# A change to a kernel

A Trainium2 kernel in Tile. Each change is traced through the code before it is run; then its result is given, and at the end why.

## The inputs

From the reference program:

~~~python
D_MODEL = 1024
BATCH = 1
SEQ = 1024
DEPTH = 1
D_CONV_BR = D_MODEL
CONV_A_WIDTH = 3
SSM_EXPAND = 2
D_SSM = SSM_EXPAND * D_MODEL
SSM_HEAD_DIM = 64
SSM_HEADS = D_SSM // SSM_HEAD_DIM
SSM_GROUPS = 4
HEADS_PER_GROUP = SSM_HEADS // SSM_GROUPS
SSM_STATE = 128
SSM_CONV_WIDTH = 4
SSM_CHUNK = 128
D_XBC = D_SSM + 2 * SSM_GROUPS * SSM_STATE
SPLIT_SIZES = (
    D_CONV_BR,
    D_CONV_BR,
    D_CONV_BR,
    D_CONV_BR,
    D_SSM,
    D_XBC,
    SSM_HEADS,
    D_MODEL,
    D_MODEL,
)
N_IN = sum(SPLIT_SIZES)
DEEPNORM_ALPHA = (2 * DEPTH) ** 0.25
DEEPNORM_BETA = (8 * DEPTH) ** -0.25
LN_EPS = 1e-5
RMS_EPS = 1e-5
DT_MIN = 1e-3
DT_MAX = 1e-1
A_INIT_MIN = 1.0
A_INIT_MAX = 16.0
kernel_name = "hybrid_shortconv_ssd_gated_merge_deepnorm"
_drawn_inputs = setup_inputs
def setup_inputs(seed: int = 0) -> dict:
    key = jax.random.key(seed)
    ks = jax.random.split(key, 20)
    f32 = jnp.float32
    nrm = lambda k, shape, s: jax.random.normal(k, shape, f32) * s
    x = jax.random.normal(ks[0], (BATCH, SEQ, D_MODEL), f32)
    ln_in_g = 1.0 + nrm(ks[1], (D_MODEL,), 0.02)
    ln_in_b = nrm(ks[2], (D_MODEL,), 0.02)
    w_in = nrm(ks[3], (DEPTH, D_MODEL, N_IN), D_MODEL ** -0.5)
    conv_a_w = nrm(ks[4], (DEPTH, CONV_A_WIDTH, D_CONV_BR), CONV_A_WIDTH ** -0.5)
    w_a_out = nrm(ks[5], (DEPTH, D_CONV_BR, D_MODEL), DEEPNORM_BETA * D_CONV_BR ** -0.5)
    conv_s_w = nrm(ks[6], (DEPTH, SSM_CONV_WIDTH, D_XBC), SSM_CONV_WIDTH ** -0.5)
    conv_s_b = nrm(ks[7], (DEPTH, D_XBC), 0.01)
    u = jax.random.uniform(ks[8], (DEPTH, SSM_HEADS), f32)
    dt0 = jnp.exp(u * (math.log(DT_MAX) - math.log(DT_MIN)) + math.log(DT_MIN))
    dt_bias = dt0 + jnp.log(-jnp.expm1(-dt0))
    a_log = jnp.log(jax.random.uniform(ks[9], (DEPTH, SSM_HEADS), f32, A_INIT_MIN, A_INIT_MAX))
    d_skip = 1.0 + nrm(ks[10], (DEPTH, SSM_HEADS), 0.1)
    norm_s_g = 1.0 + nrm(ks[11], (DEPTH, D_SSM), 0.02)
    w_s_out = nrm(ks[12], (DEPTH, D_SSM, D_MODEL), DEEPNORM_BETA * D_SSM ** -0.5)
    w_o = nrm(ks[13], (DEPTH, D_MODEL, D_MODEL), DEEPNORM_BETA * D_MODEL ** -0.5)
    ln_g = 1.0 + nrm(ks[14], (DEPTH, D_MODEL), 0.02)
    ln_b = nrm(ks[15], (DEPTH, D_MODEL), 0.02)
    return {"x": x, "ln_in_g": ln_in_g, "ln_in_b": ln_in_b, "w_in": w_in,
            "conv_a_w": conv_a_w, "w_a_out": w_a_out, "conv_s_w": conv_s_w, "conv_s_b": conv_s_b,
            "dt_bias": dt_bias, "a_log": a_log, "d_skip": d_skip, "norm_s_g": norm_s_g,
            "w_s_out": w_s_out, "w_o": w_o, "ln_g": ln_g, "ln_b": ln_b}
def setup_inputs(seed=0):
    import zlib
    import numpy as np
    out = dict(_drawn_inputs(seed))
    spreads = {}
    factors = {'conv_s_b': 8.0, 'd_skip': 4.519, 'norm_s_g': 8.0, 'ln_g': 2.878, 'ln_b': 2.865}
    for name, (base, spread) in spreads.items():
        noise = np.random.default_rng([zlib.crc32(name.encode()), seed]).standard_normal(out[name].shape)
        drawn = base * np.exp(spread * noise) if base else spread * noise
        out[name] = __import__('jax').numpy.asarray(drawn.astype(out[name].dtype))
    for name, factor in factors.items():
        out[name] = (out[name] * factor).astype(out[name].dtype)
    return out
~~~

## The kernel

This version passes the check below. Parts that the changes do not touch are left out, as marked.

~~~python
from contextlib import ExitStack
import concourse.bass as bass
import concourse.tile as tile
from concourse import mybir
from concourse._compat import with_exitstack
F32 = mybir.dt.float32
F32R = mybir.dt.float32r
AF = mybir.ActivationFunctionType
ALU = mybir.AluOpType
PSUM = bass.MemoryType.PSUM
P = 128
L = 1024
D = 1024
KT = D // P
HALF = 512
NCH = 8
H = 32
G = 4
HD = 64
HG = 4
ALPHA = 2.0 ** 0.25
EPS = 1e-5
T_U, T_B, T_C, T_ZA, T_ZS, T_X, T_BM, T_CM, T_GA, T_GS = 0, 8, 16, 24, 32, 48, 64, 68, 72, 80
C_CW, C_CB, C_CA, C_LG, C_LB, C_NG, C_D = 0, 96, 120, 144, 152, 160, 176
@with_exitstack
def trunk_kernel(ctx: ExitStack, tc: tile.TileContext, x, w_in, w_dt, w_a, w_s, w_o, par, con,
                 dt_bias, a_log, ln_in_g, ln_in_b, ln_g, ln_b, out):
    nc = tc.nc
# ... lines 29 to 35 stand in the diff
    ecum_d = tc.dram_tile([H, L], F32, name="ecum_d")
    ssq_d = [tc.dram_tile([1, L], F32, name=f"ssq_d{g}") for g in range(G)]
    rst_d = [tc.dram_tile([1, L], F32, name=f"rst_d{g}") for g in range(G)]
    cst = ctx.enter_context(tc.tile_pool(name="cst", bufs=1))
    con_t = cst.tile([P, 512], F32, name="con_t")
    ident, upper, slow, ones = (con_t[:, i * P:(i + 1) * P] for i in range(4))
    par_t = cst.tile([P, 192], F32, name="par_t")
    def pc(col):
        return par_t[:, col:col + 1]
    eps_t = cst.tile([P, 1], F32, name="eps_t")
    V.memset(eps_t, EPS)
    mv_t = cst.tile([P, NCH, 2], F32, name="mv_t")
    rs_t = cst.tile([P, NCH], F32, name="rs_t")
    nb_t = cst.tile([P, NCH], F32, name="nb_t")
# ... lines 50 to 53 left out
    def rsqrt(pool, r, v, n, tag):
        ve = pool.tile([P, n], F32, tag=tag + "a", name=tag + "a")
        q = pool.tile([P, n], F32, tag=tag + "b", name=tag + "b")
        S.activation(q, v, AF.Sqrt, bias=eps_t, scale=1.0)
        V.tensor_scalar(ve, v, EPS, -0.5, ALU.add, ALU.mult)
        V.reciprocal(r, q)
        if n == 1:
            V.scalar_tensor_tensor(q, r, ve, r, ALU.mult, ALU.mult)
        else:
            V.tensor_tensor(q, r, r, ALU.mult)
            V.tensor_tensor(q, q, ve, ALU.mult)
        V.scalar_tensor_tensor(r, q, 1.5, r, ALU.add, ALU.mult)
    def finish_stats(pool, st, mv, rs, nb, tag):
        V.bn_aggr(mv, st)
        rsqrt(pool, rs, mv[:, 1:2], 1, tag)
        V.scalar_tensor_tensor(nb, mv[:, 0:1], -1.0, rs, ALU.mult, ALU.mult)
    def sub_split(lo, full, hi, eng):
        return eng.tensor_tensor(lo, full, hi.bitcast(F32), ALU.subtract)
# ... lines 72 to 74 left out
    def pin(keep):
        traced, new = nc.cur_bb.bb.instructions, []
        for ins in reversed(traced):
            if ins is seen[0]:
                break
            new.append(ins)
        seen[0] = traced[-1]
        for ins in reversed(new if keep else []):
            if ins.engine in behind:
                tc.add_manual_dep(ins, behind[ins.engine].name,
                                  mybir.DependencyInfo(mybir.DependencyClass.NoSync, mybir.DependencyReason.DATA),
                                  reason="pin")
            behind[ins.engine] = ins
    hp = tc.alloc_tile_pool(name="hp", bufs=1, side="right", reuse_waits="tile")
    ap = ctx.enter_context(tc.tile_pool(name="A", bufs=1, reuse_waits="tile"))
    pa = ctx.enter_context(tc.tile_pool(name="PA", bufs=1, space=PSUM, reuse_waits="tile"))
    est = tc.alloc_tile_pool(name="E", bufs=1, reuse_waits="tile")
    def unit(i, name):
# ... lines 93 to 100 stand in the diff
        return ap.tile([P, HALF], F32, tag="raw", name=name, bufs=8)
    def bank(tag, name):
        return pa.tile([P, HALF], F32, tag=tag, name=name, bufs={"U": 2, "yy": 2}.get(tag, 1))
    B = {}
    PLACE = {"t2": 0, "t1": 1, "t3": 2, "t4": 3}
    def b_unit(n, k):
        i = 4 * k + PLACE[n] if n in PLACE else 16 + 4 * ("b11", "b21", "b22").index(n) + k
        B[n, k] = unit(i, f"{n}_{k}")
# ... lines 109 to 118 stand in the diff
        return ("cv", T_X + 2 * i, T_X + 2 * i + 1)
    def zp(i):
        return ("zs", T_ZS + 2 * i, T_ZS + 2 * i + 1)
    conv_pairs = [(("uc", T_U + i, T_C + i), ("bz", T_B + i, T_ZA + i)) for i in range(KT)]
    gates = [("ga", T_GA + 2 * i, T_GA + 2 * i + 1) for i in range(4)]
    gates += [("gs", T_GS + 2 * i, T_GS + 2 * i + 1) for i in range(4)]
    EARLY = 3
    pairs = [zp(0), zp(1), gates[0], ("cv", T_BM, T_CM), xp(0), xp(1)]
    group_at = {0: len(pairs) - 1}
    for g in range(1, G):
        pairs += [("cv", T_BM + g, T_CM + g), *conv_pairs[2 * g - 2], xp(2 * g), zp(2 * g), *conv_pairs[2 * g - 1],
                  xp(2 * g + 1), zp(2 * g + 1)]
        group_at[g] = len(pairs) - 1
    pairs += [gates[1], *conv_pairs[6], gates[2], gates[3], *conv_pairs[7], gates[4], gates[5], gates[6], gates[7]]
    NP = len(pairs)
    assert NP == 44
    items = [("p", p, j) for p in range(EARLY) for j in (1, 2)]
    items += [("p", p, j) for j in (3, 6, 5, 7, 4) for p in range(EARLY)]
    late = None
    for p in range(EARLY, NP):
        items += [("p", p, 1)] + ([late] if late else []) + [("p", p, j) for j in (2, 6, 5, 7, 4)]
# ... lines 140 to 146 stand in the diff
        if n >= len(items) or items[n][:2] in raws or items[n] in raws:
            return
        kind, i, j = items[n]
        if kind == "p":
            blocks = {}
            for w in ("a11", "a12", "a21", "a22"):
                k0 = (int(w[2]) - 1) * HALF
                r = est.tile([P, HALF], F32, name=f"e{i}_{w}") if i < 2 else rawt(f"raw{i}_{w}")
                SP.dma_start(r, w_in[pairs[i][int(w[1])], :, k0:k0 + HALF])
                blocks[w] = r
            raws[kind, i] = blocks
        else:
            r = rawt(f"raw_{kind}{i}_{j}")
            SP.dma_start(r, w_a[i, :, j * HALF:(j + 1) * HALF] if kind == "a" else
                         w_s[4 * i + j // 2, :, j % 2 * HALF:(j % 2 + 1) * HALF])
            raws[items[n]] = r
    def combine(p):
# ... lines 164 to 166 left out
        s1, s2 = (est.tile([P, HALF], F32, name=f"e{n}_{p}") if p < 2 and n == "s1" else
                  r["a11"] if p < 2 else ap.tile([P, HALF], F32, tag=n, name=f"{n}_{p}") for n in ("s1", "s2"))
        Gp.tensor_tensor(s1, r["a21"], r["a22"], ALU.add)
        if p < 2:
            Gp.tensor_tensor(r["a21"], r["a11"], r["a21"], ALU.subtract)
            Gp.tensor_tensor(s2, s1, r["a11"], ALU.subtract)
        else:
            Gp.tensor_tensor(s2, s1, r["a11"], ALU.subtract)
            Gp.tensor_tensor(r["a21"], r["a11"], r["a21"], ALU.subtract)
        s1s[p] = {"s1": s1, "s3": r["a21"], "s2": s2}
    def combine_last(p):
# ... lines 178 to 180 left out
        Gp.tensor_tensor(a12, a12, s1s[p]["s2"], ALU.subtract)
        s1s[p]["s4"] = a12
    def source(n):
        kind, i, j = items[n]
        if kind != "p":
            return raws[items[n]]
# ... lines 187 to 194 left out
    def prep_hi(n, eng=None):
        if n >= len(items) or n in his:
            return
        fetch(n)
        src = source(n)
        kind, i, j = items[n]
        hi = his[n] = ap.tile([P, 4, P], F32R, tag="whi", name=f"whi{kind}{i}_{j}", bufs=LA + 1)
        if eng is None:
            S.activation(flat(hi), src, AF.Copy)
        else:
            eng.tensor_copy(flat(hi), src)
    def prep_lo(n):
        if n >= len(items) or n in ops:
            return None
        kind, i, j = items[n]
        lo = ap.tile([P, 4, P], F32R, tag="wlo", name=f"wlo{kind}{i}_{j}", bufs=LA)
        ops[n] = his[n], lo
        return sub_split(flat(lo), source(n), flat(his[n]), V)
    def prep(n, eng=None):
        prep_hi(n, eng)
        return prep_lo(n)
    xs = []
    for s in range(NCH):
        xt = full_unit(s, f"x{s}")
        SP.dma_start(xt, x[s * P:(s + 1) * P, :])
        xs.append(xt)
        if s == 3:
            SP.dma_start(con_t, con)
            SP.dma_start(par_t, par)
            wdt_raw = rawt("wdt_raw")[:, :KT * H].rearrange("p (k h) -> p k h", k=KT)
            SP.dma_start(wdt_raw, w_dt)
            fetch(0)
    db_t, al_t = (cdec_t.rearrange("p h c -> p (h c)")[:, i * H:(i + 1) * H] for i in range(2))
    SP.dma_start(db_t, dt_bias.partition_broadcast(P))
    SP.dma_start(al_t, a_log.partition_broadcast(P))
    wdt = est.tile([P, KT, 2 * H], F32R, name="wdt")
    warm = rawt("warm")
    dT = [rawt("dT0"), rawt("dT1")]
# ... lines 233 to 237 left out
    def q(eng, f):
        if eng in last:
            with tc.issue_after(last[eng].ins):
# ... lines 241 to 243 left out
        last[eng] = ins
        return ins
    lst = {}
    def stats(s, i):
        if i == 0:
            lst[s] = cst.tile([P, 2, 6], F32, tag="lst", name=f"lst{s}", bufs=2)
        q(V, lambda: V.bn_stats(lst[s][:, i, :], xs[s][:, i * HALF:(i + 1) * HALF]))
        if i == 1:
            q(V, lambda: V.bn_aggr(mv_t[:, s, :], lst[s]))
    def factors(s, between=lambda: None):
        ss = slice(s, s + 2)
        ve, r0 = (cst.tile([P, 2], F32, tag=f"ln{i}", name=f"ln{i}_{s}") for i in range(2))
        r = rs_t[:, ss]
        q(S, lambda: S.activation(r0, mv_t[:, ss, 1], AF.Sqrt, bias=eps_t, scale=1.0))
        q(V, lambda: V.tensor_scalar(ve, mv_t[:, ss, 1], EPS, -0.5, ALU.add, ALU.mult))
        between()
        q(V, lambda: V.reciprocal(r, r0))
        q(V, lambda: V.tensor_tensor(r0, r, r, ALU.mult))
        q(V, lambda: V.tensor_tensor(r0, r0, ve, ALU.mult))
        q(V, lambda: V.scalar_tensor_tensor(r, r0, 1.5, r, ALU.add, ALU.mult))
        q(V, lambda: V.scalar_tensor_tensor(nb_t[:, ss], mv_t[:, ss, 0], -1.0, r, ALU.mult, ALU.mult))
    def norm(s, eng):
        xt, r, nb = xs[s], rs_t[:, s:s + 1], nb_t[:, s:s + 1]
        if eng is V:
            q(V, lambda: V.tensor_scalar(xt, xt, r, nb, ALU.mult, ALU.add))
        else:
            q(S, lambda: S.activation(xt, xt, AF.Identity, bias=nb, scale=r))
    hf = [{}, {}]
    def evac(hf_i, k, ps):
        if k % 4 not in hf[hf_i]:
            hf[hf_i][k % 4] = full_unit(8 + 2 * (k % 4) + hf_i, f"hf{hf_i}{k % 4}")
        full = hf[hf_i][k % 4][:, k // 4 * HALF:(k // 4 + 1) * HALF]
        q(S, lambda: S.activation(full, ps, AF.Identity, bias=pc(C_LB + k), scale=pc(C_LG + k)))
        name = {(0, 0): "b11", (0, 1): "b21", (1, 1): "b22"}.get((hf_i, k // 4))
        if name:
            u = b_unit(name, k % 4)
            q(V, lambda: V.tensor_copy(u[:, 0, :], full))
            q(V, lambda: sub_split(u[:, 1, :], full, u[:, 0, :], V))
# ... lines 282 to 284 left out
    trs = [bank(t, f"tr0{i}") for i, t in enumerate(("U", "cx", "yy", "yy", "U", "c4", "tr", "st"))]
# ... lines 286 to 294 left out
    Gp.tensor_copy(wdt[:, :, 0:H], wdt_raw)
    Gp.tensor_tensor(wdt[:, :, H:], wdt_raw, wdt[:, :, 0:H].bitcast(F32), ALU.subtract)
    with tc.issue_after(last[V].ins):
        last[V] = prep(0, V)
    for s in (0, 1, 3, 2):
        for k in range(KT):
            PE.transpose(trs[k][:, s % 4 * P:(s % 4 + 1) * P], xs[s][:, k * P:(k + 1) * P], ident)
    for k in range(KT):
        evac(0, k, trs[k])
# ... lines 304 to 316 left out
    def second_half():
        order = (0, 4, 1, 5, 2, 6, 3, 7)
        trs = {k: bank(("c4", "tr", "st")[i % 3], f"tr1{k}") for i, k in enumerate(order)}
        for k in order:
            for s in (4, 5, 7, 6):
                PE.transpose(trs[k][:, s % 4 * P:(s % 4 + 1) * P], xs[s][:, k * P:(k + 1) * P], ident)
            evac(1, k, trs[k])
    def quarter_sums():
        for k in range(4):
            b11, b21 = hf[0][k][:, :HALF], hf[0][k][:, HALF:]
            b12, b22 = hf[1][k][:, :HALF], hf[1][k][:, HALF:]
            tt = cv(f"t12_{k}"), cv(f"t34_{k}")
            t = {"t1": tt[0][:, :HALF], "t2": tt[0][:, HALF:], "t3": tt[1][:, :HALF], "t4": tt[1][:, HALF:]}
# ... lines 330 to 333 left out
            for n in ("t2", "t1", "t3", "t4"):
                u = b_unit(n, k)
                S.activation(u[:, 0, :], t[n], AF.Copy)
                sub_split(u[:, 1, :], t[n], u[:, 0, :], V)
    def dt_project(hf_i):
        dps = bank("c4", f"dps{hf_i}")
        steps = [(k, "b11") for k in range(4)] + ([(k, "t1") for k in range(4)] if hf_i else [])
        steps += [(k, "b22" if hf_i else "b21") for k in range(4, KT)]
        for i, (k, n) in enumerate(steps):
# ... lines 343 to 345 left out
        S.activation(dT[hf_i][:2 * H, :], dps[:2 * H, :], AF.Copy)
    w4 = []
    def dt_turn():
# ... lines 349 to 352 left out
        w4.append(cv("w4").rearrange("p (i h c) -> p i h c", i=4, h=H))
        v = w4[0][:, 0]
        S.activation(v, trd3[:, :, 0:H].rearrange("p c h -> p h c"), AF.Copy)
        V.tensor_tensor(v, v, trd3[:, :, H:].rearrange("p c h -> p h c"), ALU.add)
        V.tensor_tensor(v, v, db_t.unsqueeze(2).to_broadcast([P, H, NCH]), ALU.add)
    def dt_steps():
# ... lines 359 to 362 left out
        S.activation(e, e, AF.Exp, bias=0.0, scale=-1.0)
# ... lines 364 to 397 left out
        for i in range(2):
            rows = slice(i * 16, (i + 1) * 16)
            SP.dma_start(cum_d[rows, :].rearrange("h (c l) -> (h c) l", c=NCH), cT[:, i, :])
            SP.dma_start(ecum_d[rows, :].rearrange("h (c l) -> (h c) l", c=NCH), eT[:, i, :])
        yield
    kept, taken = {}, set()
    def take(p, o1, o2):
        kind, ta, tb = pairs[p]
        if kind == "uc":
            i = ta - T_U
            def scale():
                kept[i] = cv(f"acc{i}")
                S.activation(kept[i], o1, AF.Copy, scale=pc(C_CA + 3 * i + 2))
            def conv():
                acc = kept[i]
                for d in (1, 2):
                    V.scalar_tensor_tensor(acc[:, d:], o1[:, :L - d], pc(C_CA + 3 * i + 2 - d), acc[:, d:], ALU.mult, ALU.add)
            steps = [lambda: V.tensor_tensor(o1, o2, o1, ALU.mult), scale, conv]
        elif kind == "bz":
            i = ta - T_B
            def first():
                V.tensor_tensor(o1, o1, kept.pop(i), ALU.mult)
                S.activation(o2, o2, AF.Silu)
            steps = [first, lambda: V.tensor_tensor(o2, o2, o1, ALU.mult), lambda: SP.dma_start(ya_d[i], o2)]
        elif kind == "cv":
            o = {}
            def bias(t, r):
                j = t - T_X
                o[t] = cv(f"cv{t}")
                S.activation(o[t], r, AF.Identity, bias=pc(C_CB + j), scale=pc(C_CW + 4 * j + 3))
            def tap(t, r, d):
                c = C_CW + 4 * (t - T_X) + 3 - d
                V.scalar_tensor_tensor(o[t][:, d:], r[:, :L - d], pc(c), o[t][:, d:], ALU.mult, ALU.add)
# ... lines 431 to 434 left out
            steps = [lambda: bias(ta, o1), lambda: (tap(ta, o1, 1), bias(tb, o2)), lambda: tap(ta, o1, 2),
                     lambda: tap(ta, o1, 3), lambda: (tap(tb, o2, 1), close(ta)), lambda: tap(tb, o2, 2),
                     lambda: tap(tb, o2, 3), lambda: close(tb)]
        else:
            def gate(t, r):
                S.activation(r, r, AF.Silu if kind == "zs" else AF.Sigmoid)
                S.dma_start({"zs": lambda: zs_d[(t - T_ZS) // 4][:, (t - T_ZS) % 4, :], "ga": lambda: sga_d[t - T_GA],
                             "gs": lambda: sgs_d[t - T_GS]}[kind](), r)
            steps = [lambda: gate(ta, o1), lambda: gate(tb, o2)]
        steps[-1] = (lambda f: lambda: (f(), taken.add(p)))(steps[-1])
# ... lines 445 to 447 left out
        else:
            for d, f in enumerate(steps):
                later.setdefault(now[0] + d, []).append(f)
    later, now = {}, [0]
    sd = {}
    XT, ZS, BC, EM, YT, XD, XW, CB, BS, ST = ({} for _ in range(10))
    def srows(g, c):
        return slice(c * P, (c + 1) * P)
    def s_load(n):
        g, c = divmod(n, NCH)
        cs = srows(g, c)
        for i in range(2):
            EM[n, i] = sd["p"].tile([P, HG, P], F32, tag="em", name=f"em{n}_{i}", bufs=4)
            h0 = 8 * g + 4 * i
            SP.dma_start(EM[n, i], cum_d[h0:h0 + HG, cs].partition_broadcast(P))
        BC[n] = sd["p"].tile([P, 2, P], F32, tag="bc", name=f"bc{n}", bufs=2)
        SP.dma_start(BC[n], bc_d[g][:, :, cs])
    def s_load_x(n):
        g, c = divmod(n, NCH)
        XT[n] = sd["p"].tile([P, 4, P], F32, tag="x", name=f"xT{n}", bufs=2)
        SP.dma_start(XT[n], xg_d[g][:, :, srows(g, c)])
    def s_load_y(n):
        g, c = divmod(n, NCH)
        YT[n] = sd["p"].tile([P, 4, P], F32, tag="y", name=f"y{n}", bufs=2)
        if c > 0:
            for i in range(2):
                src = ecum_d[8 * g:8 * g + 8, srows(g, c)].rearrange("(t i) l -> i t l", i=2)[i]
                SP.dma_start(YT[n][i * HD:(i + 1) * HD], src.partition_broadcast(HD))
    def s_load_z(n):
        g, c = divmod(n, NCH)
        ZS[n] = sd["p"].tile([P, 4, P], F32, tag="z", name=f"z{n}", bufs=1)
        SP.dma_start(ZS[n], zs_d[g][:, :, srows(g, c)])
    def s_decay(n, i):
        g, c = divmod(n, NCH)
        em = EM[n, i]
        for h in range(HG):
            S.activation(em[:, h, :], em[:, h, :], AF.Relu, bias=cum_t[:, 8 * g + 4 * i + h, c:c + 1], scale=-1.0)
        for j in range(2 if i else 0):
            S.activation(EM[n, j], EM[n, j], AF.Exp, bias=0.0, scale=-1.0)
    def s_turn(n, i):
        g, c = divmod(n, NCH)
        ps = bank("tr", f"tr{n}_{i}")
# ... lines 490 to 492 left out
        if i == 0:
# ... lines 494 to 496 left out
            CB[n] = sd["p"].tile([P, P], F32, tag="cb", name=f"cb{n}", bufs=1)
            V.tensor_tensor(CB[n], ps[:, 384:512], upper, ALU.mult)
            if c < NCH - 1:
                BS[n] = sd["p"].tile([P, P], F32, tag="bs", name=f"bs{n}", bufs=2)
                S.activation(BS[n], ps[:, 256:384], AF.Copy)
        xd = sd["p"].tile([P, HG, HD], F32, tag="xd", name=f"xd{n}_{i}", bufs=2)
        V.tensor_tensor(xd, ps[:, 0:256].rearrange("p (h d) -> p h d", h=HG),
                        dt_t[:, hs, c].unsqueeze(2).to_broadcast([P, HG, HD]), ALU.mult)
        XD[n, i] = xd
    def s_mask(n):
        for i in range(2):
            V.tensor_tensor(EM[n, i], EM[n, i], CB[n].unsqueeze(1).to_broadcast([P, HG, P]), ALU.mult)
    def s_weigh(n):
        g, c = divmod(n, NCH)
        for i in range(2 if c < NCH - 1 else 0):
            hs = slice(8 * g + 4 * i, 8 * g + 4 * i + HG)
            xw = XW[n, i] = sd["p"].tile([P, HG, HD], F32, tag="xw", name=f"xw{n}_{i}", bufs=2)
            Gp.tensor_tensor(xw, XD[n, i], dte_t[:, hs, c].unsqueeze(2).to_broadcast([P, HG, HD]), ALU.mult)
    YA, YB, NS_ = {}, {}, {}
    def s_main(n):
        g, c = divmod(n, NCH)
# ... lines 518 to 528 left out
        if c < NCH - 1:
            st = bank("st", f"st{n}")
            for i in range(2):
                PE.matmul(st[:, i * 256:(i + 1) * 256], lhsT=BS[n], rhs=XW[n, i].rearrange("p h d -> p (h d)"),
                          start=True, stop=True)
            if c == 0:
                ST[g] = sd["p"].tile([P, HALF], F32, tag="S", name=f"S{g}", bufs=1)
                S.activation(ST[g], st, AF.Copy)
            else:
                s3 = ST[g].rearrange("p (h d) -> p h d", h=8)
                Gp.tensor_tensor(s3, s3, cdec_t[:, 8 * g:8 * g + 8, c].unsqueeze(2).to_broadcast([P, 8, HD]), ALU.mult)
                NS_[n] = st
    def s_state(n):
        if n in NS_:
            g = n // NCH
            V.tensor_tensor(ST[g], NS_[n], ST[g], ALU.add)
    def s_rows(n):
        g, c = divmod(n, NCH)
        y = YT[n].rearrange("p t l -> p (t l)")
        if c > 0:
            V.tensor_tensor(y, YB[n], y, ALU.mult)
            V.tensor_tensor(y, YA[n], y, ALU.add)
        else:
            S.activation(y, YA[n], AF.Copy)
    def s_gate(n):
        g, c = divmod(n, NCH)
        y = YT[n]
        for t in range(4):
            V.scalar_tensor_tensor(y[:, t, :], XT[n][:, t, :], pc(C_D + 4 * g + t), y[:, t, :], ALU.mult, ALU.add)
    def s_gate_z(n):
        V.tensor_tensor(YT[n], YT[n], ZS[n], ALU.mult)
    def s_square(n):
        S.activation(ZS[n], YT[n], AF.Square)
    def s_fold(n):
        z = ZS[n]
        Gp.tensor_tensor(z[:, 0:2, :], z[:, 0:2, :], z[:, 2:4, :], ALU.add)
        Gp.tensor_tensor(z[:, 0, :], z[:, 0, :], z[:, 1, :], ALU.add)
    def s_store(n):
        g, c = divmod(n, NCH)
        SP.dma_start(gat_d[g][:, :, srows(g, c)], YT[n])
    def s_sum(n):
        g, c = divmod(n, NCH)
        ps = bank("tr", f"trs{n}")
        PE.matmul(ps[0:1, 256:384], lhsT=ones[:, 0:1], rhs=ZS[n][:, 0, :], start=True, stop=True)
        row = sd["p"].tile([1, P], F32, tag="row", name=f"row{n}", bufs=1)
        S.activation(row, ps[0:1, 256:384], AF.Copy, scale=1.0 / 512.0)
# ... lines 575 to 577 left out
    def group_rstd(g):
        ms = cst.tile([P, NCH], F32, tag="ms", name=f"ms{g}")
        Gp.dma_start(ms, ssq_d[g].squeeze(0).rearrange("(p c) -> p c", c=NCH))
        r = cst.tile([P, NCH], F32, tag="rr", name=f"rr{g}")
        rsqrt(cst, r, ms, NCH, "rq")
        Gp.dma_start(rst_d[g].squeeze(0).rearrange("(p c) -> p c", c=NCH), r)
    NS = G * NCH
    micro = []
    def stage(*fs):
        fs = [f for f in fs if f[1] < NS]
        if fs:
            micro.append((max(f[1] for f in fs) // NCH, fs))
# ... lines 590 to 597 left out
        stage((s_main, n), (s_decay, n + 1, 0), (s_load_z, n))
        stage((s_rows, n), (s_decay, n + 1, 1), (s_load, n + 2))
        stage((s_gate, n))
        stage((s_turn, n + 1, 0), (s_gate_z, n), (s_load_y, n + 1))
        stage((s_turn, n + 1, 1), (s_square, n), (s_state, n), (s_load_x, n + 2))
        stage((s_mask, n + 1), (s_weigh, n + 1), (s_fold, n))
        stage((s_sum, n), (s_store, n))
    def start_post():
        sd["p"].release()
        xp_ = sd["x"] = tc.alloc_tile_pool(name="X", bufs=1, reuse_waits="tile")
        for k in range(KT):
# ... lines 609 to 639 stand in the diff
        return bank(("U", "cx", "yy", "tr", "U", "c4", "yy", "st")[n_bank[0] % 8], name)
    def mm3(ps, hi, lo, k, u, start, stop):
        PE.matmul(ps, lhsT=hi[:, k, :], rhs=u[:, 0, :], start=start, stop=False)
        PE.matmul(ps, lhsT=hi[:, k, :], rhs=u[:, 1, :], start=False, stop=False)
# ... lines 644 to 652 stand in the diff
                abank[hf_i] = pbank(f"p_wa{j}_{hf_i}")
            for k in range(4):
                mm3(abank[hf_i], hi, lo, k, Y["a", 4 * kh + k, hf_i], kh == 0 and k == 0, kh == 1 and k == 3)
        if kh == 1:
            banks = dict(abank)
            def gate():
                for hf_i in range(2):
# ... lines 660 to 749 stand in the diff
             (0, 4): "cx", (1, 4): "tr", (2, 4): "st"}
    def item_p(p, j, hi, lo):
        early = p < EARLY
        if j == 1:
            U[p] = bank(EBANK[p, 1] if early else "U", f"pU{p}")
            O[p] = [otile(f"oa{p}") if p != 2 else est.tile([P, L], F32, name="oa2"), None]
        if O[p][1] is None and (j == 7 or early and j == 5):
            O[p][1] = otile(f"ob{p}") if p != 2 else est.tile([P, L], F32, name="ob2")
        if j in (1, 6, 7):
            ps = U[p]
        elif early:
            ps = bank(EBANK[p, j], f"p{j}_{p}")
        elif j in (5, 3):
# ... lines 763 to 765 left out
        else:
            ps = bank("cx", f"p{j}_{p}")
        bn = PROD[j][1]
        for k in range(4):
            first = k == 0 and (early and j in (1, 2, 3, 4, 5) or j in (1, 2, 5, 4))
            u = B[bn, k]
            PE.matmul(ps, lhsT=hi[:, k, :], rhs=u[:, 0, :], start=first, stop=False, skip_group_check=True)
            PE.matmul(ps, lhsT=hi[:, k, :], rhs=u[:, 1, :], start=False, stop=False, skip_group_check=True)
            PE.matmul(ps, lhsT=lo[:, k, :], rhs=u[:, 0, :], start=False, stop=(k == 3), skip_group_check=True)
        oa, ob = O[p]
        oal, oah = oa[:, :HALF], oa[:, HALF:]
        if ob is not None:
            obl, obh = ob[:, :HALF], ob[:, HALF:]
        def add(out, psum, more):
            f = lambda: V.tensor_tensor(out, psum, more, ALU.add)
            if early:
                f()
            else:
                sums.setdefault(now[0] + 1, []).append(f)
        if j == 1:
            S.activation(oal, ps, AF.Copy)
        elif j == 2:
            add(oal, ps, oal)
        elif j == 4:
            add(obl, ps, obl)
            if early:
                take(p, *O.pop(p))
        elif early:
            if j == 3:
                S.activation(oah, ps, AF.Copy)
            elif j == 6:
                add(oah, ps, oah)
            elif j == 5:
                add(oah, ps, oah)
                S.activation(obh, ps, AF.Copy)
            else:
                add(obh, ps, obh)
                S.activation(obl, ps, AF.Copy)
        elif j == 6:
            S.activation(oah, ps, AF.Copy)
        elif j == 7:
            S.activation(obl, ps, AF.Copy)
            add(obh, C4[p], obl)
        elif j == 3:
            add(oah, ps, oah)
            sums[now[0] + 1].append(lambda: take(p, *O.pop(p)))
    sums = {}
    first_of = {}
    for n, it in enumerate(items):
        if it[0] == "p" and it[2] == 1:
            first_of[n] = it[1]
    START = 7 * EARLY
    dt_work, first_cv = None, -1
    for n, (kind, i, j) in enumerate(items):
        now[0] = n
# ... lines 821 to 834 left out
        hi, lo = ops.pop(n)
        ops[n] = None
        if kind == "p":
            item_p(i, j, hi, lo)
            if n == 2 * EARLY - 1:
                dt_project(0)
                second_half()
            if n == 3 * EARLY - 1:
                quarter_sums()
            if n == 4 * EARLY + 1:
                dt_project(1)
                dt_turn()
            if n == START - 1:
                est.release()
# ... lines 849 to 856 stand in the diff
            if next(dt_work, "done") == "done":
                dt_work = None
        for f in sums.pop(n, ()):
            f()
        for f in later.pop(n, ()):
            f()
        if kind == "p" and n >= START:
            if micro:
                if group_at[micro[0][0]] in taken:
                    for f, *a in micro.pop(0)[1]:
# ... lines 867 to 885 stand in the diff
        for k in range(KT):
            mh, ml = (M[k, s // 4][:, v, s % 4 * P:(s % 4 + 1) * P] for v in range(2))
            w = WO[k, lo // HALF]
            cols = slice(lo % HALF, lo % HALF + n)
            PE.matmul(ps, lhsT=mh, rhs=w[:, 0, cols], start=(k == 0), stop=False)
            PE.matmul(ps, lhsT=mh, rhs=w[:, 1, cols], start=False, stop=False)
            PE.matmul(ps, lhsT=ml, rhs=w[:, 0, cols], start=False, stop=(k == KT - 1))
        V.tensor_tensor(res[s][:, sl], ps, res[s][:, sl], ALU.add)
        V.bn_stats(st[s][:, i, :], res[s][:, sl])
    def norm_out(s, n):
        last_row = s == NCH - 1
        r = res[s]
        mv = cst.tile([P, 2], F32, tag="mv", name=f"mv{s}", bufs=2)
        rs, nb = (cst.tile([P, 1], F32, tag="w" + n_, name=f"{n_}{s}", bufs=2) for n_ in ("rs", "nb"))
        finish_stats(cst, st[s][:, :n, :], mv, rs, nb, "lo")
        cut = 832 if last_row else 0
        if last_row:
            V.scalar_tensor_tensor(r[:, :cut], r[:, :cut], mv[:, 0:1], lg[:, :cut], ALU.subtract, ALU.mult)
            V.scalar_tensor_tensor(r[:, :cut], r[:, :cut], rs, lb[:, :cut], ALU.mult, ALU.add)
            S.dma_start(out[s * P:(s + 1) * P, :cut], r[:, :cut])
        sl = slice(cut, D)
        S.activation(r[:, sl], r[:, sl], AF.Identity, bias=nb, scale=rs)
# ... lines 908 to 915 stand in the diff
        if s == 0:
            st[1] = cst.tile([P, 3, 6], F32, tag="st", name="st1", bufs=2)
            for i in range(2):
                for t in range(2):
                    project(t, i, i * HALF, HALF)
        elif s == NCH - 1:
            for i, (lo, n) in enumerate(((0, 512), (512, 256), (768, 256))):
                project(s, i, lo, n)
        elif s > 1:
            for i in range(2):
# ... lines 926 to 931 stand in the diff
def _layout(inputs):
    import numpy as np
    a = {k: np.asarray(v) for k, v in inputs.items()}
    w = a["w_in"][0]
    main = np.concatenate([w[:, :9216], w[:, 9248:]], axis=1)
    def tiles(m):
        k, n = m.shape
        return m.reshape(k // P, P, n // P, P).transpose(2, 1, 0, 3).reshape(n // P, P, k)
    def cols(m):
        return m.reshape(-1, P).T
    csw, caw = a["conv_s_w"][0], a["conv_a_w"][0]
    par = np.concatenate([
        csw.reshape(4, 24, P).transpose(2, 1, 0).reshape(P, 96),
        cols(a["conv_s_b"][0]),
        caw.reshape(3, KT, P).transpose(2, 1, 0).reshape(P, 24),
        cols(a["ln_in_g"]), cols(a["ln_in_b"]), cols(a["norm_s_g"][0]),
# ... lines 948 to 952 left out
    return {
        "x": a["x"][0],
        "w_in": tiles(main),
        "w_dt": w[:, 9216:9248].reshape(KT, P, H).transpose(1, 0, 2),
        "w_a": tiles(a["w_a_out"][0]),
        "w_s": a["w_s_out"][0].reshape(G, 4, P, 4, 2, P).transpose(0, 3, 2, 4, 1, 5).reshape(16, P, D),
        "w_o": a["w_o"][0].reshape(KT, P, D),
        "par": par, "con": con,
        "dt_bias": a["dt_bias"][0], "a_log": a["a_log"][0],
        "ln_in_g": a["ln_in_g"], "ln_in_b": a["ln_in_b"],
        "ln_g": a["ln_g"][0], "ln_b": a["ln_b"][0],
    }
def kernel(**inputs):
# ... lines 966 to 972 left out
    for name, a in _layout(inputs).items():
        a = _np.ascontiguousarray(a)
        arrays[f"in_{name}_dram"] = a
        args.append(nc.dram_tensor(f"in_{name}_dram", a.shape, _mybir.dt.from_np(a.dtype), kind="ExternalInput").ap())
    args.append(nc.dram_tensor("out_0_dram", (L, D), F32, kind="ExternalOutput").ap())
# ... lines 978 to 980 left out
    return r.results[0]["out_0_dram"].reshape(1, L, D)
~~~

## The check

Each version is built for the chip and then run in the instruction-level simulator with its race detector on. The run must end, and the outputs must be finite and agree with the reference within bounds. A version can fail by a data race, a semaphore race, a deadlock, NaN or inf, wrong values, a read of memory that it has not written, or a refusal by the build. The simulator fills memory that was never written with NaN and refuses most reads of bytes that still belong to an earlier tile. Tile gives a tile its slot at its first write; tiles of one tag take their slots in the order in which the code first writes them, while other ready work may be reordered; a deadlock over slots is found when the kernel is built.

## Change 1, to the kernel above

~~~diff
--- before.py
+++ after.py
@@ -29,7 +29,7 @@
     V, S, Gp, PE, SP = nc.vector, nc.scalar, nc.gpsimd, nc.tensor, nc.sync
     def dram(name, n):
         return [tc.dram_tile([P, L], F32, name=f"{name}{j}") for j in range(n)]
-    yag_d, sgs_d, sga_d, ya_d, res_d = (dram(n, KT) for n in ("yag_d", "sgs_d", "sga_d", "ya_d", "res_d"))
+    yag_d, sgs_d, sga_d, ya_d = (dram(n, KT) for n in ("yag_d", "sgs_d", "sga_d", "ya_d"))
     xg_d, gat_d, zs_d = ([tc.dram_tile([P, 4, L], F32, name=f"{n}{g}") for g in range(G)] for n in ("xg_d", "gat_d", "zs_d"))
     bc_d = [tc.dram_tile([P, 2, L], F32, name=f"bc_d{g}") for g in range(G)]
     cum_d = tc.dram_tile([H, L], F32, name="cum_d")
@@ -93,8 +93,12 @@
         return hp.tile([P, 2, HALF], F32R, tag=f"q{i}", name=name)
     def full_unit(i, name):
         return hp.tile([P, L], F32, tag=f"q{i}", name=name)
-    def otile(name):
-        return ap.tile([P, L], F32, tag="O", name=name, bufs=4)
+    n_o = [0]
+    def otile(name, i=None):
+        if i is None:
+            i = n_o[0] % 4
+            n_o[0] += 1
+        return ap.tile([P, L], F32, tag=f"O{i}", name=name)
     def cv(name):
         return ap.tile([P, L], F32, tag="cv", name=name, bufs=2)
     def rawt(name):
@@ -109,10 +113,6 @@
         return B[n, k]
     POST = [16 + k for k in range(4)] + [20 + k for k in range(4)]
     POST += [4 * k + PLACE[n] for n in ("t2", "t1", "t3", "t4") for k in range(4)] + [24 + k for k in range(4)]
-    n_post = [0]
-    def post_unit(name):
-        n_post[0] += 1
-        return unit(POST[(n_post[0] - 1) % 28], name)
     PROD = {1: ("a11", "b11"), 2: ("a12", "b21"), 3: ("s4", "b22"), 4: ("a22", "t4"),
             5: ("s1", "t1"), 6: ("s2", "t2"), 7: ("s3", "t3")}
     def xp(i):
@@ -140,7 +140,11 @@
         late = ("p", p, 3)
     items.append(late)
     items += [("a", j, kh) for j in range(KT) for kh in range(2)]
-    items += [("s", g, j) for g in range(G) for j in range(KT)]
+    WAVE = 3
+    s_order = [(g, j) for gs in ((0, 1), (2, 3)) for j in range(WAVE) for g in gs]
+    s_order += [(g, j) for j in range(WAVE, KT) for g in range(G)]
+    items += [("s", g, j) for g, j in s_order]
+    item_at = {it: n for n, it in enumerate(items)}
     LA, LF = 3, 5
     raws, s1s, ops = {}, {}, {}
     def fetch(n):
@@ -609,31 +613,44 @@
             r = xtile(k % 7, f"ya{k}")
             SP.dma_start(r, ya_d[k])
             ya_raw[k] = r
+    def turn_ya(k):
+        halves("a", k, ya_raw[k], (2 * k, 2 * k + 1), eng=Gp)
     def xtile(i, name, dt=F32, shape=(P, L)):
         return sd["x"].tile(list(shape), dt, tag=f"x{i}", name=name)
-    ya_raw, Y, acc, sga, M, WO = {}, {}, {}, {}, {}, {}
-    def halves(s, k, src, rest_later=False):
+    ya_raw, Y, sga, M, WO, sy = {}, {}, {}, {}, {}, {}
+    def post_unit(i, name):
+        return unit(POST[i], name) if i < 28 else xtile(i - 28, name, F32R, (P, 2, HALF))
+    def halves(s, k, src, places, rest_later=False, eng=None):
         parts = [src[:, hf_i * HALF:(hf_i + 1) * HALF] for hf_i in range(2)]
-        us = [post_unit(f"{s}_{k}{hf_i}") for hf_i in range(2)]
+        us = [post_unit(i, f"{s}_{k}{hf_i}") for hf_i, i in enumerate(places)]
         for hf_i in range(2):
             Y[s, k, hf_i] = us[hf_i]
             S.activation(us[hf_i][:, 0, :], parts[hf_i], AF.Copy)
         def rests():
-            for u, part in zip(us, parts):
-                sub_split(u[:, 1, :], part, u[:, 0, :], V)
+            for u, part, e in zip(us, parts, (V, eng or V)):
+                sub_split(u[:, 1, :], part, u[:, 0, :], e)
         if rest_later:
             later.setdefault(now[0] + 1, []).append(rests)
         else:
             rests()
-    def prep_y(g, k):
-        rb = otile(f"rb{g}_{k}")
-        SP.dma_start(rb, rst_d[g].squeeze(0).partition_broadcast(P))
-        y = otile(f"gt{4 * g + k}")
+    YP = list(range(16, 32)) + list(range(16))
+    GT = [("x", 4), ("x", 5), ("x", 6), ("o", 2), ("o", 3)]
+    rb_t = {}
+    def place(where, name):
+        kind, i = where
+        return xtile(i, name) if kind == "x" else otile(name, i) if kind == "o" else cv(name)
+    def prep_y(t):
+        g, k = divmod(t, 4)
+        if k == 0:
+            rb_t[g] = cv(f"rb{g}")
+            SP.dma_start(rb_t[g], rst_d[g].squeeze(0).partition_broadcast(P))
+        rb = rb_t[g]
+        y = place(GT[t % 5], f"gt{t}")
         SP.dma_start(y, gat_d[g][:, k, :])
         def work():
-            V.scalar_tensor_tensor(y, y, pc(C_NG + 4 * g + k), rb, ALU.mult, ALU.mult)
-            halves(f"y{g}", k, y, True)
-        later.setdefault(now[0] + (2 if items[now[0]][0] == "s" else 1), []).append(work)
+            V.scalar_tensor_tensor(y, y, pc(C_NG + t), rb, ALU.mult, ALU.mult)
+            halves("y", t, y, YP[2 * t:2 * t + 2], True)
+        later.setdefault(now[0] + 1, []).append(work)
     n_bank = [0]
     def pbank(name):
         n_bank[0] += 1
@@ -644,9 +661,17 @@
         PE.matmul(ps, lhsT=lo[:, k, :], rhs=u[:, 0, :], start=False, stop=stop)
     hcols = (slice(0, HALF), slice(HALF, L))
     abank = {}
+    a0, s0 = item_at["a", 0, 0], item_at["s", 0, 0]
+    y_at = {}
+    for t, i in enumerate((1, 3, 5, 6, 8, 10, 11, 13, 14, 15, 16, 17, 18, 19, 19, 20)):
+        y_at.setdefault(a0 + i, []).append(t)
+    SG = [("x", 5), ("x", 6), ("x", 4), ("c", 0), ("c", 0), ("o", 2), ("o", 3), ("o", 1)]
+    gy_at = {s0 + 5: 0, s0 + 7: 1, s0 + 9: 2}
+    for j in range(WAVE, KT):
+        gy_at[item_at["s", 1 if j == KT - 1 else 0, j]] = j
     def item_a(j, kh, hi, lo):
         if kh == 0:
-            sga[j] = otile(f"sga{j}")
+            sga[j] = otile(f"sga{j}", j % 2)
             SP.dma_start(sga[j], sga_d[j])
         for hf_i in range(2):
             if kh == 0:
@@ -660,90 +685,83 @@
                     V.tensor_tensor(sga[j][:, hcols[hf_i]], banks[hf_i], sga[j][:, hcols[hf_i]], ALU.mult)
             sums.setdefault(now[0] + 1, []).append(gate)
             later.setdefault(now[0] + 2, []).append(lambda: SP.dma_start(yag_d[j], sga[j]))
-        elif 1 <= j < 7:
-            prep_y((j - 1) // 4, (j - 1) % 4)
     gy = {}
-    def load_gy(j, names=("sg", "yg")):
-        for n in names:
-            gy[n, j] = otile(f"{n}{j}")
-            SP.dma_start(gy[n, j], {"sg": sgs_d, "yg": yag_d}[n][j])
-    def split_wo(k, hf_i, u):
-        r = rawt(f"raw_wo{k}_{hf_i}")
-        SP.dma_start(r, w_o[k, :, hcols[hf_i]])
+    def load_gy(j):
+        M[j] = place(SG[j], f"sg{j}")
+        SP.dma_start(M[j], sgs_d[j])
+        gy[j] = otile(f"yg{j}", j % 2 if j < KT - 1 else 0)
+        SP.dma_start(gy[j], yag_d[j])
+    def split_m(j, hf_i, u):
+        part = M[j][:, hcols[hf_i]]
+        M[j, hf_i] = u
+        S.activation(u[:, 0, :], part, AF.Copy)
+        sub_split(u[:, 1, :], part, u[:, 0, :], V)
+    raw_wo = {}
+    def load_wo(k, hf_i):
+        raw_wo[k, hf_i] = rawt(f"raw_wo{k}_{hf_i}")
+        SP.dma_start(raw_wo[k, hf_i], w_o[k, :, hcols[hf_i]])
+    def split_wo(k, hf_i, u, eng=None):
         WO[k, hf_i] = u
-        def work():
-            S.activation(u[:, 0, :], r, AF.Copy)
-            sub_split(u[:, 1, :], r, u[:, 0, :], V)
-        if hf_i:
-            work()
-        else:
-            later.setdefault(now[0] + 1, []).append(work)
-    norm_t = {}
+        r = raw_wo.pop((k, hf_i))
+        S.activation(u[:, 0, :], r, AF.Copy)
+        sub_split(u[:, 1, :], r, u[:, 0, :], eng or V)
+    norm_t, res = {}, {}
+    def load_norm(n, where, src):
+        t = norm_t[n] = post_unit_f(*where, n)
+        SP.dma_start(t, src.partition_broadcast(P))
+    def post_unit_f(kind, i, name):
+        return full_unit(POST[i], name) if kind == "q" else place((kind, i), name)
+    RES = [("q", 2), ("q", 3), ("o", 0), ("o", 3), ("o", 1)]
+    def load_res(s):
+        r = res[s] = post_unit_f(*RES[s % 5], f"res{s}")
+        SP.dma_start(r, x[s * P:(s + 1) * P, :])
     def residual(s):
-        if s == 0:
-            for i, (n, src) in enumerate((("ag", ln_in_g), ("ab", ln_in_b))):
-                t = norm_t[n] = full_unit(POST[20 + i], n)
-                SP.dma_start(t, src.partition_broadcast(P))
-        r = full_unit(POST[22 + s % 2], f"rs{s}")
-        SP.dma_start(r, x[s * P:(s + 1) * P, :])
-        def work():
-            if s == 0:
-                for t in norm_t.values():
-                    S.activation(t, t, AF.Copy, scale=ALPHA)
-            S.activation(r, r, AF.Identity, bias=nb_t[:, s:s + 1], scale=rs_t[:, s:s + 1])
-            Gp.tensor_tensor(r, r, norm_t["ag"], ALU.mult)
-            Gp.tensor_tensor(r, r, norm_t["ab"], ALU.add)
-            Gp.dma_start(res_d[s], r)
-        later.setdefault(now[0] + 1, []).append(work)
+        r = res[s]
+        S.activation(r, r, AF.Identity, bias=nb_t[:, s:s + 1], scale=rs_t[:, s:s + 1])
+        Gp.tensor_tensor(r, r, norm_t["ag"], ALU.mult)
+        Gp.tensor_tensor(r, r, norm_t["ab"], ALU.add)
     def item_s(g, j, hi, lo):
         if g == 0:
-            acc[j] = xtile(j, f"acc{j}") if j < 7 else cv("acc7")
-        ps = [pbank(f"p_ws{g}_{j}_{i}") for i in range(2)]
+            sy[j] = [pbank(f"p_ws{j}_{i}") for i in range(2)]
+        ps = sy[j]
         for hf_i in range(2):
             for k in range(4):
-                mm3(ps[hf_i], hi, lo, k, Y[f"y{g}", k, hf_i], k == 0, k == 3)
-        if g < 3 and j in (1, 3, 5, 7)[:4 if g < 2 else 2]:
-            y_next = 4 * g + 6 + j // 2
-            prep_y(y_next // 4, y_next % 4)
-        if g in (1, 2) and j % 2 == 0:
-            residual(4 * (g - 1) + j // 2)
-        if g == 1 and j == KT - 1:
-            load_gy(0)
-        if g == 2 and j < KT - 1:
-            load_gy(j + 1)
-        if g == 2 and j == KT - 1 or g == 3 and j < KT - 1:
-            load_gy((j + 1) % KT, ("sg",))
+                mm3(ps[hf_i], hi, lo, k, Y["y", 4 * g + k, hf_i], g == 0 and k == 0, g == G - 1 and k == 3)
         def evac():
             for hf_i in range(2):
                 sl = hcols[hf_i]
-                part = acc[j][:, sl]
-                if g == 0:
-                    S.activation(part, ps[hf_i], AF.Copy)
-                elif g < 3:
-                    V.tensor_tensor(part, ps[hf_i], part, ALU.add)
-                    if g == 2:
-                        V.tensor_tensor(part, part, gy["sg", j][:, sl], ALU.mult)
-                        V.tensor_tensor(part, part, gy["yg", j][:, sl], ALU.add)
-                else:
-                    sg = gy["sg", j][:, sl]
-                    V.tensor_tensor(sg, ps[hf_i], sg, ALU.mult)
-                    V.tensor_tensor(part, part, sg, ALU.add)
-                    u = M[j, hf_i] = post_unit(f"m{j}_{hf_i}")
-                    S.activation(u[:, 0, :], part, AF.Copy)
-                    sub_split(u[:, 1, :], part, u[:, 0, :], V)
-        if g == 3 and j == KT - 1:
-            evac()
-        else:
-            sums.setdefault(now[0] + 1, []).append(evac)
-        if g == 3:
-            if j < 4:
-                split_wo(j, 0, unit(POST[8 + j], f"wo{j}_0"))
-            if 1 <= j < 5:
-                split_wo(3 + j, 0, xtile(j - 1, f"wo{3 + j}_0", F32R, (P, 2, HALF)))
-            if j == 5:
-                for n, i, src in (("lg", 4, ln_g), ("lb", 5, ln_b)):
-                    norm_t[n] = xtile(i, n)
-                    SP.dma_start(norm_t[n], src.partition_broadcast(P))
+                V.tensor_tensor(M[j][:, sl], ps[hf_i], M[j][:, sl], ALU.mult)
+                V.tensor_tensor(M[j][:, sl], M[j][:, sl], gy[j][:, sl], ALU.add)
+                if j == KT - 1:
+                    split_m(j, hf_i, post_unit(31 if hf_i == 0 else 15, f"m{j}_{hf_i}"))
+        if g == G - 1:
+            if j == KT - 1:
+                evac()
+            else:
+                sums.setdefault(now[0] + 1, []).append(evac)
+        if j == KT - 1:
+            if g < 2:
+                for k in range(4 * g, 4 * g + 4):
+                    load_wo(k, 0)
+            else:
+                for k in range(4 * (g - 2), 4 * (g - 2) + 4):
+                    load_wo(k, 1)
+            if g == 1:
+                for k in range(4):
+                    split_m(k, 0, post_unit(16 + k, f"m{k}_0"))
+                    split_wo(k, 0, post_unit(20 + k, f"wo{k}_0"))
+            if g == 2:
+                for k in range(4):
+                    if k < 3:
+                        split_m(4 + k, 0, post_unit(24 + k, f"m{4 + k}_0"))
+                    split_wo(4 + k, 0, post_unit(27 + k, f"wo{4 + k}_0"))
+            if g == 3:
+                for n, i, src in (("ag", 0, ln_in_g), ("ab", 1, ln_in_b)):
+                    load_norm(n, ("q", i), src)
+                for t in range(2):
+                    load_res(t)
+                for k in range(4):
+                    split_wo(k, 1, post_unit(4 + k, f"wo{k}_1"))
     U, C4, O = {}, {}, {}
     EBANK = {(0, 1): "U", (1, 1): "yy", (2, 1): "yy", (0, 2): "cx", (1, 2): "U", (2, 2): "cx",
              (0, 3): "c4", (1, 3): "tr", (2, 3): "st", (0, 5): "cx", (1, 5): "tr", (2, 5): "st",
@@ -849,8 +867,15 @@
                 sd["p"] = tc.alloc_tile_pool(name="S", bufs=1, reuse_waits="tile")
         elif kind == "a":
             item_a(i, j, hi, lo)
+            if i == 0 and j == 0:
+                turn_ya(6)
+                turn_ya(7)
         else:
             item_s(i, j, hi, lo)
+        for t in y_at.get(n, ()):
+            prep_y(t)
+        if n in gy_at:
+            load_gy(gy_at[n])
         if n == START - 1:
             dt_work = dt_steps()
         if n >= START and dt_work is not None and n != first_cv:
@@ -867,19 +892,25 @@
                         f(*a)
                 if not micro:
                     start_post()
-            if i == NP - 1 and j in (2, 6, 5, 7):
+            if i == NP - 1 and j in (2, 6, 5, 7, 4, 3):
                 assert not micro
-                for k in range(2):
-                    kk = 2 * (2, 6, 5, 7).index(j) + k
-                    halves("a", kk, ya_raw[kk])
+                turn_ya((2, 6, 5, 7, 4, 3).index(j))
         pin(n >= START)
-    for k in range(KT):
-        split_wo(k, 1, unit(POST[12 + k], f"wo{k}_1"))
+    for n in norm_t.values():
+        S.activation(n, n, AF.Copy, scale=ALPHA)
+    residual(0)
+    for k in range(4, KT):
+        split_wo(k, 1, post_unit(4 + k, f"wo{k}_1"))
+    residual(1)
+    load_res(2)
+    for k, i in enumerate((12, 13, 14, 33, 34, 32)):
+        split_m(k, 1, post_unit(i, f"m{k}_1"))
+    split_m(6, 1, ap.tile([P, 2, HALF], F32R, tag="cv", name="m6_1", bufs=2))
+    load_norm("lg", ("c", 0), ln_g)
+    load_norm("lb", ("o", 2), ln_b)
+    residual(2)
     lg, lb = norm_t["lg"], norm_t["lb"]
-    res, st = {}, {}
-    def load_res(s):
-        res[s] = otile(f"res{s}")
-        SP.dma_start(res[s], res_d[s])
+    st = {}
     def project(s, i, lo, n):
         sl = slice(lo, lo + n)
         ps = pbank(f"p_wo{s}_{i}")[:, :n]
@@ -908,8 +939,6 @@
         Gp.tensor_tensor(r[:, sl], r[:, sl], lg[:, sl], ALU.mult)
         Gp.tensor_tensor(r[:, sl], r[:, sl], lb[:, sl], ALU.add)
         SP.dma_start(out[s * P:(s + 1) * P, sl], r[:, sl])
-    for s in range(3):
-        load_res(s)
     for s in range(NCH):
         if s != 1:
             st[s] = cst.tile([P, 3, 6], F32, tag="st", name=f"st{s}", bufs=2)
@@ -926,6 +955,7 @@
                 project(s, i, i * HALF, HALF)
         if s + 3 < NCH:
             load_res(s + 3)
+            residual(s + 3)
         norm_out(s, 3 if s == NCH - 1 else 2)
     sd["x"].release()
     hp.release()
~~~

### Trace

1. The hunks in order.
- `res_d` is dropped.
- `otile` moves from tag "O" (bufs=4) to tags `O0`..`O3`, one slot each; space is unchanged.
- `post_unit(i)` maps to `q{POST[i]}` for i<28, else `x{i-28}`.
- The s items are reordered: for j 0..2 groups 0,1, then 2,3; for j 3..7 groups 0..3.
- `prep_y` uses `GT`, `YP` and a `cv` tile `rb`.
- `y_at`, `gy_at`, `SG`, `RES` fix the schedule; `sga` uses O0/O1.
- `item_s` accumulates four groups in one bank pair `sy[j]`; `M`, `WO`, `res` get new places.
- `turn_ya` timing and the tail are rewritten.

2. Positions. Write Pi for post place i. There are 16 a items, so s0=a0+16. `s_order`: s0+0..5 = (0,0),(1,0),(0,1),(1,1),(0,2),(1,2); +6..11 the same with groups 2,3; j=3 at +12..15; j=7 at +28..31. `gy_at`: s0+5→0, +7→1, +9→2, +12→3, +16→4, +20→5, +24→6, +29→7.

3. Are the y halves traced before their matmuls? `prep_y(t)` at n, `work` at n+1, `rests` at n+2, both after that step's item; first safe use is n+3.
- t=3 at a0+6, needed at a0+16.
- t=7 at a0+13, ready a0+16, needed a0+17.
- t=11 at a0+17, ready a0+20, needed (2,0)=a0+22.
- t=15 at a0+20: `rests` at a0+22, needed (3,0)=a0+23. Margin zero, but met.

4. Do y places overrun live tiles? t 0..7 take P16..31, t 8..15 take P0..15, which hold the a halves (2k, 2k+1). t=8 is loaded at a0+14 but writes P0,P1 in `work` at a0+15, after the item. Those hold k=0, last read at (7,0)=a0+14. t=12 writes P8,9 at a0+19, after the last a item. P16..19 are POST entries for t3 (P8..11 t2, P12..15 t1, P16..19 t3, P20..23 t4, P24..27 b22). All B reads end at the late j=3 item, before a0. t=6,7 take x0..x3 at a0+12 and a0+14; `ya_raw` is consumed by a0.

5. `turn_ya` against B units. For the last pair the order is 1, late 3 of the previous pair, 2, 6, 5, 7, 4, 3.
- After j=2: k=0 → P0,1 = q16,17 (b11, read at j=1).
- After j=6: P2,3 (b11).
- After j=5: P4,5 (b21, read at j=2); after j=7: P6,7.
- After j=4: P8,9 (t2, read at j=6); after j=3: P10,11.
- At a0: P12..15 (t1, read at j=5).
All are dead when overwritten. `ya7` shares x0 with `ya0`; its DMA is traced in `start_post` before `turn_ya(0)` reads `ya0`, an arrangement whose lines (`xtile(k % 7, ...)`) are unchanged. It is issued once `ya0` is released after j=2. `Y["a",6]` is first needed at a0+1 (kh=1), and `turn_ya(7)` is traced at a0. `Gp` in `sub_split` touches SBUF only, and the kernel already has `Gp.tensor_tensor(wdt[:, :, H:], ...)` writing F32R.

6. The GT staging ring (x4,x5,x6,O2,O3). t=0 loads x4 at a0+1; `ya4` was consumed before a0. Reuse distance is five; t=9 (O3) at a0+15 is freed at a0+17, t=14 takes O3 at a0+19. t=15 takes x4 at a0+20 after t=10 (a0+16, freed a0+18). O2/O3 at a0+6/a0+8 follow the final pair tiles, long taken.

7. The `cv` ring, two slots. rb0 at a0+1, last read a0+7; rb1 at a0+8, last read a0+14; rb2 at a0+14; rb3 at a0+18, last read a0+21. sg3 at s0+12 and sg4 at s0+16 take both slots. `M[3]` is last read by `split_m(3,1)` in the tail, `M[4]` by `split_m(4,1)`. Then `m6_1` and `lg` take the freed slots. Bytes match: [P,2,512] F32R is 4 KiB. No third live tile.

8. `sga` on O(j%2): sga_j is loaded at a0+2j; sga_{j-2} is stored at a0+2(j-2)+1+2 = a0+2j-1, earlier in trace.

9. `gy` and `M` places.
- sg0 x5 at a0+21: t=11 freed a0+19. sg1 x6 at a0+23: t=12 freed a0+20. sg2 x4 at a0+25: t=15 freed a0+22.
- yg0 O0 at s0+5, read by evac at s0+8; yg2 O0 at s0+9. yg1 O1 at s0+7, evac s0+10; yg3 at s0+12, evac s0+16. yg2 evac s0+12; yg4 O0 at s0+16, evac s0+20; yg5 O1 at s0+20, evac s0+24; yg6 O0 at s0+24, evac s0+28.
- sg7 O1 and yg7 O0 at s0+29, both free. sg5 O2, sg6 O3 follow t=13,14.
Every load precedes its evac.

10. PSUM. `pbank` cycles U,cx,yy,tr,U,c4,yy,st. The first wave holds six consecutive banks; U and yy appear at most twice with bufs 2, and single tags once per eight. j=3 takes the seventh and eighth at s0+12; j=4 at s0+16 wraps onto j=0's, evacuated at s0+8. Each group owns a bank, `start` only at g==0,k==0. The result sg·Σ+yg equals the old (Σ₀..₂·sg+yg)+ps₃·sg.

11. The j=7 items. Y group g sits at: g0 P16..23, g1 P24..31, g2 P0..7, g3 P8..15.
- g=1 writes P16..23: group 0, finished at s0+28.
- g=2 writes P24..26 and P27..30: group 1, finished.
- g=3: m7 at P31 and P15, after its own matmuls; ag/ab P0,1; res0,1 P2,3; wo0..3_1 P4..7.
- Tail: wo4..7_1 P8..11; m0..2_1 P12..14; m3_1 x5 (M0 split), m4_1 x6 (M1), m5_1 x4 (M2). `lb` O2 after M5; res2 O0 after yg7; res3 O3 after M6; res4 O1 after M7; res5 P2 is loaded at s=2 after `norm_out(0)`; res7 O0 at s=4 after `norm_out(2)`.
`M[k,h]` and `WO[k,h]` exist for all sixteen pairs. `norm_t` holds only ag, ab when ALPHA is applied.

12. The `raw` ring, eight slots. Loads: wo0..3_0 at s0+28, wo4..7_0 at +29, wo0..3_1 at +30, wo4..7_1 at +31. At +28, item raws fetched ahead may be live: with LA=3, items 29..31 are probably prepped already (the calling lines are left out). At +29 eight wo raws are requested, with the first four read after `split_m`. At +30 four more reuse the first four, read at +29; at +31 they reuse those read at +30. No load waits on a reader traced behind a blocked slot, provided the item raws are read by +29. `prep_lo(31)` needs a `wlo` slot (bufs 3) freed by item 28, which depends on none of these loads.

13. Space. Pool X uses x0..x6 at 4 KiB as before; no new tag.

14. Weighing. No certain fault appears. The riskiest access is (3,0) reading t=15's low half, closed by `rests` at a0+22 preceding item a0+23. Next is the full `raw` ring at s0+29, where a slot deadlock is possible only if the unprinted prefetch lines hold item raws longer. The forecast is a pass.

Verdict before the run: it passes the check (chance of passing: 77 in 100).

### Result

The version passed the check.

## Why change 1 passed

A near version read memory that it had not written, or went out of bounds:

~~~text
RuntimeError: Attempt to read data for sbuf tensor y_150_10513 (id: 1676) accessed memory that's potentially conflicting with
  - a_70_9636 (line 93, id: 1549)
~~~

From that version to this one:

~~~diff
--- before.py
+++ after.py
@@ -663,6 +663,7 @@
     abank = {}
     a0, s0 = item_at["a", 0, 0], item_at["s", 0, 0]
-    y_at = {n: t for t, n in enumerate([a0 + i for i in (1, 3, 5, 6, 8, 10, 11, 13, 14, 15)] + [s0 + i for i in range(5)])}
-    y_at[s0 + 5] = 15
+    y_at = {}
+    for t, i in enumerate((1, 3, 5, 6, 8, 10, 11, 13, 14, 15, 16, 17, 18, 19, 19, 20)):
+        y_at.setdefault(a0 + i, []).append(t)
     SG = [("x", 5), ("x", 6), ("x", 4), ("c", 0), ("c", 0), ("o", 2), ("o", 3), ("o", 1)]
     gy_at = {s0 + 5: 0, s0 + 7: 1, s0 + 9: 2}
@@ -872,6 +873,6 @@
         else:
             item_s(i, j, hi, lo)
-        if n in y_at:
-            prep_y(y_at[n])
+        for t in y_at.get(n, ()):
+            prep_y(t)
         if n in gy_at:
             load_gy(gy_at[n])
~~~

The tightest place is the low half of the last y tile. `prep_y(t)` at item n queues `work` for n+1, and `halves(..., True)` queues `rests`, the writer of `u[:, 1, :]`, for n+2. The loop traces the item before `later.pop(n, ())`, so by the code the first safe reader is item n+3. Item `("s", 3, 0)` is s0+7 = a0+23 and reads t=12..15. The last entry `20` puts t=15 at a0+20 and `rests` at a0+22, one item ahead, with nothing to spare. Room comes from `19, 19`, two tiles at one item, which `for t in y_at.get(n, ())` allows.

The near version had `y_at[s0 + 5] = 15`: `work` at s0+6, `rests` at s0+7, behind that item's matmuls. Only t=15 missed; t=14 at s0+4 had `rests` at s0+6. The message names `y_150`, t=15, half 0, which `YP[30]` = 14 places in `POST[14]`, the slot `turn_ya(7)` gave `a_70`. The reader is likely `rhs=u[:, 1, :]` in `mm3` at k=3: bytes not yet written under the new name, which the check refuses as still belonging to the earlier tile. Neither version was run on the chip.

The trace in hindsight. The forecast was right. Step 3 decided it: "`rests` at a0+22, needed (3,0)=a0+23", the read that the near version lost; step 14 named it the riskiest access. Step 12 rested on left-out lines ("probably prepped already", the `wlo` slot freed by item 28); the pass settles that the `raw` ring does not deadlock at s0+29 in this build. Step 5 argued `ya7` on x0 and the `Gp` write of F32R from existing lines; the build and the simulator accepted both.

To carry over. When a change reschedules preparation that is deferred through a table such as `later`, count for the last tile the item at which its final deferred write is traced, and check that it comes before the first item that reads those bytes, given that the loop traces the item first.
